# A change to a kernel

A Trainium2 kernel in raw Bass. Each change is traced through the code before it is run; then its result is given, and at the end why.

## The inputs

From the reference program:

~~~python
D_MODEL = 1024
BATCH = 1
SEQ = 1024
DEPTH = 2
ML_HEADS = 4
ML_DK = 64
ML_DV = 128
ML_CHUNK = 64
CONV_K = 4
GLA_HEADS = 4
GLA_DK = 64
GLA_DV = 128
GLA_CHUNK = 64
GLA_LOWRANK = 16
GLA_TAU = 16.0
ML_QK_W = ML_HEADS * ML_DK
ML_V_W = ML_HEADS * ML_DV
GLA_QK_W = GLA_HEADS * GLA_DK
GLA_V_W = GLA_HEADS * GLA_DV
AB_SPLITS = (2 * ML_QK_W, ML_V_W, ML_V_W, ML_HEADS, ML_HEADS, GLA_QK_W, GLA_QK_W, GLA_V_W, GLA_V_W, GLA_LOWRANK)
AB_IN = sum(AB_SPLITS)
AB_OUT = ML_V_W + GLA_V_W
SWA_Q_HEADS = 16
SWA_KV_HEADS = 2
SWA_HEAD_DIM = 64
SWA_GROUP = SWA_Q_HEADS // SWA_KV_HEADS
WINDOW = 128
ROT_DIM = SWA_HEAD_DIM // 4
ROPE_THETA = 500000.0
QKV_W = (SWA_Q_HEADS + 2 * SWA_KV_HEADS) * SWA_HEAD_DIM
N_GROUPS = 4
EXPERTS_PER_GROUP = 8
N_EXPERTS = N_GROUPS * EXPERTS_PER_GROUP
TOP_K = 2
D_FF_EXPERT = 512
MOE_BLOCK = 128
EPS = 1e-6
kernel_name = "hybrid_mlstm_gla_swa_hmoe"
F32 = jnp.float32
~~~

The reference program's inputs, by name, type and shape:

~~~text
x: float32 [1, 1024, 1024]
positions: int32 [1, 1024]
mix_norm: float32 [2, 1024]
ffn_norm: float32 [2, 1024]
final_norm: float32 [1024]
ab_w_in: float32 [1, 1024, 3096]
ab_conv_w: float32 [1, 4, 512]
ab_conv_b: float32 [1, 512]
ml_igate_b: float32 [1, 4]
ml_fgate_b: float32 [1, 4]
ml_head_norm: float32 [1, 512]
gla_w_lr_up: float32 [1, 16, 256]
gla_gate_b: float32 [1, 256]
gla_head_norm: float32 [1, 512]
ab_w_out: float32 [1, 1024, 1024]
swa_w_qkv: float32 [1, 1024, 1280]
swa_b_qkv: float32 [1, 1280]
swa_sinks: float32 [1, 16]
swa_w_o: float32 [1, 1024, 1024]
swa_b_o: float32 [1, 1024]
router_group_w: float32 [2, 1024, 4]
router_group_b: float32 [2, 4]
router_expert_w: float32 [2, 1024, 32]
router_expert_b: float32 [2, 32]
expert_w_gate: float32 [2, 32, 1024, 512]
expert_w_up: float32 [2, 32, 1024, 512]
expert_w_down: float32 [2, 32, 512, 1024]
~~~

## The kernel

This version passes the check below. Parts that the changes do not touch are left out, as marked.

~~~python
from contextlib import ExitStack
import concourse.bass as bass
from concourse import mybir
F32 = mybir.dt.float32
F32R = mybir.dt.float32r
I32 = mybir.dt.int32
U32 = mybir.dt.uint32
ALU = mybir.AluOpType
ACT = mybir.ActivationFunctionType
AX = mybir.AxisListType
ds = bass.ds
P = 128
BANK = 512
EPS = 1e-6
NEG = -1e30
ML_HEADS, GLA_HEADS, DK, DV = 4, 4, 64, 128
# ... lines 17 to 20 left out
Q_HEADS, KV_HEADS, HEAD_DIM, WINDOW = 16, 2, 64, 128
# ... lines 22 to 30 left out
class Memory:
    def __init__(self, nc, ctx, prefix, keeper=None):
        self.nc, self.ctx, self.prefix, self.sems = nc, ctx, prefix, []
        if keeper is None:
            ctx.callback(self.clear)
        else:
            self.sems = keeper.sems
    def clear(self):
        if self.sems:
            self.nc.clear_and_free_semaphores(self.sems)
            self.nc.all_engine_barrier()
    def sb(self, name, shape, dtype=F32):
        return self.ctx.enter_context(self.nc.sbuf_tensor(f"{self.prefix}_{name}", shape, dtype))
    def ps(self, name, shape, dtype=F32):
        return self.ctx.enter_context(self.nc.psum_tensor(f"{self.prefix}_{name}", shape, dtype))
    def sem(self, name):
        self.sems.append(self.nc.alloc_semaphore(f"{self.prefix}_{name}"))
        return self.sems[-1]
# ... lines 49 to 57 left out
    def __init__(self, mem):
        self.hot, self.top = mem.sb("hot", [P, 2, 2, N_EXPERTS]), mem.sb("top", [P, 2, 8])
        self.rows_u, self.rows_y = mem.sb("rows_u", [P, TABLE], I32), mem.sb("rows_y", [P, TABLE], I32)
        self.late, self.levels = mem.sb("late", [P, 2, 8]), mem.sb("levels", [1, 1], I32)
        small = mem.sb("choice", [P, 8])
        self.g_top, self.g_idx, self.idx, self.g_flags = small[:, 0:1], small[:, 1:2], small[:, 2:3], small[:, 4:8]
# ... lines 64 to 68 left out
        self.made, self.masked, self.flags = y[:, 0:256], y[:, 256:288], y[:, 288:320]
        self.reached, self.level = y[:, 320:338].rearrange("p (k l) -> p k l", k=2), y[:, 338:354].rearrange("p (k l) -> p k l", k=2)
        self.below, self.slot, self.place = y[:, 354:356], y[:, 356:358], y[:, 358:360]
# ... lines 72 to 97 left out
        last = v.memset(logits[:, 0, 4:36], 0.0)
    else:
        last = v.tensor_tensor(logits[:, t, 4:36], logits[:, t - 1, 4:36], R.both[:, t - 1], ALU.add)
# ... lines 101 to 121 left out
        last = v.tensor_scalar(R.slot_hot[:, k], c["iota"][:], R.slot[:, k:k + 1], None, ALU.is_equal)
# ... lines 123 to 125 left out
        last = mm(entered, R.slot_hot[:, k], R.block_hot[:, k].rearrange("p l n -> p (l n)"), start=(k == 0), stop=(k == 1))
# ... lines 127 to 140 left out
def make_tables(v, dve, R):
    v.tensor_scalar(R.none, R.made, 0.0, float(UNUSED + 1), ALU.is_equal, ALU.mult)
    dve.drain()
    v.scalar_tensor_tensor(R.table, R.made, -1.0, R.none, ALU.add, ALU.add)
    dve.drain()
    v.tensor_copy(R.rows_y[:], R.table)
    dve.drain()
# ... lines 148 to 154 stand in the diff
    w_gate, w_up = by_partition("expert_w_gate"), by_partition("expert_w_up")
    w_down = A["expert_w_down"][layer].rearrange("e (a k p) n -> e a p k n", p=P, a=2)
    with ExitStack() as ctx:
        mem = Memory(nc, ctx, f"exp{layer}", keeper)
        two = lambda name, shape, dt=F32: [mem.sb(f"{name}{j}", shape, dt) for j in range(2)]
# ... lines 160 to 165 stand in the diff
            last_parts = Memory(nc, under, f"exp{layer}l", keeper).sb("last_parts", [P, 1024])
        (last_hi, last_lo), hot = split_tensor(mem, "last", [P, 1024]), mem.sb("hot", [P, 8, P], F32R)
        hid_hi, hid_lo = split_tensor(mem, "hid", [P, 4, P])
        silu, hid = mem.sb("silu", [P, BANK]), mem.sb("hid", [P, BANK])
        rows_u, rows_y = R.rows_u, R.rows_y
        g_top, g_sum, g_shift, top = mem.sb("g_top", [P, 8]), mem.sb("g_sum", [P, 8]), mem.sb("g_shift", [P, 8, 4]), mem.sb("top", [P, 2, 8])
        late, w_last, token, tokens, w_slot = mem.sb("late", [P, 2, 8]), mem.sb("w_last", [P, 8]), mem.sb("token", [P, 1]), mem.sb("tokens", [P, 8]), mem.sb("w_slot", [P, 1])
# ... lines 173 to 185 stand in the diff
        loaded_count = lambda unit: (unit[0] * (UNITS // RAW) + (4 + unit[1]) // RAW + 1) * 16
        lo_count = lambda unit: unit[0] * (UNITS // SPLIT) + (4 + unit[1]) // SPLIT + 2
        done_count = lambda unit: number(unit) + 1 + SPLIT
# ... lines 189 to 212 left out
        def gpsimd(pool):
            pool.sem_inc(y_free, 1)
            def scatter(e):
                pool.wait_ge(y_copied, e + 2)
                pool.indirect_dma_start(y_rows, bass.IndirectOffsetOnAxis(ap=rows_y[:, e:e + 1], axis=0), y[e % 2][:], None,
                                        bounds_check=2047, oob_is_err=False).then_inc(scattered[e % 2], 16)
            def finish(e):
# ... lines 220 to 237 stand in the diff
                scatter(e)
                if e == 0:
                    pool.wait_ge(scattered[1], 16)
                    pool.sem_inc(y_free, 1)
                if e + 4 < E:
                    gather(e + 4)
                if e >= 1:
                    finish(e - 1)
            if not weighted:
                after.until_first_tile(pool)
                scatter(E - 1)
        def tensor(pe):
            pe.sem_inc(unit_done, SPLIT)
            pe.sem_inc(hid_turned_s, 1)
            def turn_x(e, j, pair):
                pe.wait_ge(gathered[j], 16 * pair + 16)
                for k in range(8):
                    last = nc.tensor.transpose(x_turned[:, k], x_rows[j][:, k * P:(k + 1) * P], c["ident"][:])
                last.then_inc(x_turned_s, 1)
            def multiply(unit, x_parts, k0, K, outs, first, last_unit):
                s = split_slot(unit)
                pe.wait_ge(lo_ready[s], lo_count(unit))
                w_hi, w_lo = (part[:].rearrange("p (k n) -> p k n", k=K) for part in split[s])
                hi, lo = x_parts
                for k in range(K):
                    for n, out in enumerate(outs):
                        cols = slice(n * BANK, (n + 1) * BANK)
                        for t, (x, w) in enumerate(((hi, w_hi), (hi, w_lo), (lo, w_hi))):
                            last = nc.tensor.matmul(out, x[:, k0 + k], w[:, k, cols], start=(first and k == 0 and t == 0),
                                                    stop=(last_unit and k == K - 1 and t == 2))
                last.then_inc(unit_done, 1)
            def gate_up(e, unit):
                pair, u = unit
                pe.wait_ge(x_cols_s, e + 1)
                pe.wait_ge(hid_ready, e + 1)
                for m, out in enumerate((gate_out, up_out)):
                    for half in range(2):
                        multiply((pair, u + 2 * m + half), (x_hi, x_lo), 4 * half, 4, [out[:]], half == 0, half == 1)
# ... lines 276 to 281 left out
            def turn_hid(e):
                pe.wait_ge(hid_ready, e + 2)
                for k in range(4):
                    last = nc.tensor.transpose(hid_turned[:, k], hid[:, k * P:(k + 1) * P], c["ident"][:])
                last.then_inc(hid_turned_s, 1)
            x_diag = [last_parts[:, half * BANK:(half + 1) * BANK] for half in range(2)]
            def spread_weights():
                pe.wait_ge(diag_made, 1)
                for half in range(2):
                    last = nc.tensor.matmul(y_out[:, half * BANK:(half + 1) * BANK], c["ones"][:],
# ... lines 292 to 300 stand in the diff
            with pe.Fori(0, last_pair) as pair:
# ... lines 302 to 311 left out
        def scalar(act):
            def make_hi(unit):
                act.wait_ge(raw_ready[raw_slot(unit)], loaded_count(unit))
                act.wait_ge(unit_done, number(unit) + 1)
                nc.scalar.activation(split[split_slot(unit)][0][:], raw[raw_slot(unit)][:], ACT.Copy).then_inc(hi_ready, 1)
            def x_high(e):
                act.wait_ge(x_turned_s, e + 1)
                nc.scalar.activation(x_hi[:], x_turned[:], ACT.Copy).then_inc(x_hi_s, 1)
            def silu_of(e, gate_unit):
                act.wait_ge(unit_done, done_count(gate_unit))
                act.wait_ge(hid_ready, e + 1)
                nc.scalar.activation(silu[:], gate_out[:], ACT.Silu).then_inc(silu_done, 1)
            def hid_high(e):
                act.wait_ge(hid_turned_s, e + 2)
                nc.scalar.activation(hid_hi[:], hid_turned[:], ACT.Copy).then_inc(hid_hi_s, 1)
            def copy_y(e, j, down_unit):
                act.wait_ge(unit_done, done_count(down_unit))
# ... lines 329 to 343 stand in the diff
            make_hi((-1, 14))
# ... lines 345 to 370 left out
        def vector(dve):
# ... lines 372 to 378 left out
            def x_low(e):
                dve.wait_ge(x_hi_s, e + 1)
                nc.vector.tensor_tensor(x_lo[:], x_turned[:], x_hi[:].bitcast(F32), ALU.subtract).then_inc(x_cols_s, 1)
            def silu_times_up(e, up_unit):
                dve.wait_ge(unit_done, done_count(up_unit))
                dve.wait_ge(silu_done, e + 1)
                dve.wait_ge(hid_turned_s, e + 1)
                nc.vector.tensor_tensor(hid[:], silu[:], up_out[:], ALU.mult).then_inc(hid_ready, 1)
            def hid_low(e):
# ... lines 388 to 395 stand in the diff
            dve.drain()
# ... lines 397 to 403 stand in the diff
            v.tensor_reduce(g_sum[:], g_shift[:], AX.X, ALU.add)
# ... lines 405 to 419 left out
                v.tensor_tensor(last_parts[:].rearrange("p (t n) -> p t n", t=8), bc(c["ident"][:], 1, 8), bc(w_last[:], 2, P), ALU.mult)\
# ... lines 421 to 483 left out
def experts_over(nc, keeper, c, A, layer, R, u_rows, y_rows):
    w_gate = A["expert_w_gate"][layer].rearrange("e (p k) n -> e p k n", p=P)
    w_up = A["expert_w_up"][layer].rearrange("e (p k) n -> e p k n", p=P)
    w_down = A["expert_w_down"][layer].rearrange("e (k p) n -> e p k n", p=P)
# ... lines 488 to 498 stand in the diff
        names = ("weights", "gathered", "x_turned_", "x_cols_", "multiplied", "silued", "hid_", "hid_turned_", "hid_cols_", "y_made", "y_copied", "scattered", "stored", "ended")
        s = {n: mem.sem(n) for n in names}
        def each_block(engine, body, first=None, last=None):
# ... lines 502 to 518 left out
        def gpsimd(pool):
            def clear():
                nc.gpsimd.memset(x_rows[:], 0.0)
                pool.sem_inc(s["stored"], 1)
                pool.drain()
            def end():
                pool.sem_inc(s["ended"], 1)
            def body(b, e):
                nc.gpsimd.tensor_copy(idx_u[:], R.rows_u[:, ds(b + E, 1)])
                pool.drain()
                pool.indirect_dma_start(x_rows[:], None, u_rows, bass.IndirectOffsetOnAxis(ap=idx_u[:], axis=0),
                                        bounds_check=1023, oob_is_err=False).then_inc(s["gathered"], 16)
                pool.wait_ge(s["y_copied"], b + 1)
                nc.gpsimd.tensor_copy(idx_y[:], R.rows_y[:, ds(b + E, 1)])
                pool.drain()
                pool.indirect_dma_start(y_rows, bass.IndirectOffsetOnAxis(ap=idx_y[:], axis=0), y[:], None,
                                        bounds_check=2047, oob_is_err=False).then_inc(s["scattered"], 16)
                pool.wait_ge(s["scattered"], 16 * b + 16)
                pool.sem_inc(s["stored"], 1)
            each_block(pool, body, clear, end)
# ... lines 539 to 543 left out
                    last = nc.tensor.transpose(x_turned[:, k], x_rows[:, k * P:(k + 1) * P], c["ident"][:])
# ... lines 545 to 553 left out
                    last = nc.tensor.transpose(hid_turned[:, k], hid[:, k * P:(k + 1) * P], c["ident"][:])
# ... lines 555 to 584 left out
def load_first_units(sp, A, layer, raw, raw_ready, slots=range(6)):
    for m, (name, e) in enumerate((("expert_w_gate", 0), ("expert_w_up", 0), ("expert_w_gate", 1))):
        src = A[name][layer, e].rearrange("(p a k) n -> a p k n", p=P, a=2)
        for half in range(2):
            s = 2 * m + half
# ... lines 590 to 600 stand in the diff
# ... lines 601 to 635 left out
    at, row_loads = 0, []
# ... lines 637 to 649 left out
    for layer in range(2):
# ... lines 651 to 653 left out
def fill_patterns(nc, c, pool):
# ... lines 655 to 660 left out
    down, up = ([[-1, P]], 1), ([[1, P]], -1)
# ... lines 662 to 670 left out
        part = c["swa_add"][:, slot]
# ... lines 672 to 679 left out
# ... lines 680 to 688 stand in the diff
            first = Memory(nc, under, "l0s")
# ... lines 690 to 696 left out
            first.sb("pad", [P, 8, 1024])
            w_raw = first.sb("w_raw", [P, 8, 1024])
        w_hi, w_lo = split_tensor(mem, "w", [P, 8, 1024])
# ... lines 700 to 710 left out
        gain_row, r_cols = mem.sb("gain_row", [P, 1024]), mem.sb("r_cols", [P, 8, P])
# ... lines 712 to 736 left out
        root, scale, square = mem.sb("root", [P, T]), mem.sb("scale", [P, T]), mem.sb("square", [P, DV])
        pairs = [mem.ps(f"pair{j}", [P, 1024]) for j in range(4)]
        bank = lambda n: pairs[n // 2][:, (n % 2) * BANK:(n % 2 + 1) * BANK]
        x_turned = [chunks(pairs[2 + j][:]) for j in range(2)]
        AB, C_, G24, G13 = (bank(n) for n in (4, 5, 6, 7))
# ... lines 742 to 747 stand in the diff
                 "u_hi_made", "u_lo_made", "small_made", "small_copied", "unit_hi_made", "unit_lo_made", "unit_done", "made", "taken", "gated",
                 "cleared", "if_turned", "if_made", "gates_log", "logf_made", "cum_made", "r_made", "diag_made", "z_made", "z_abs", "z_min", "z_logged",
# ... lines 750 to 752 left out
# ... lines 753 to 759 stand in the diff
# ... lines 760 to 767 left out
        place = lambda i: (i + 5) % UNITS
        taken_after = lambda n: n if n <= GATES else n - (VALUES - GATES)
        with nc.Block() as block:
# ... lines 771 to 836 left out
            def _(pool):
# ... lines 838 to 853 left out
                g.tensor_tensor(shifted[:].rearrange("p t h s -> p (t h) s"), bc(c["ident"][:], 1, 32),
                                bc(r[:].rearrange("p t h -> p (t h)"), 2, P), ALU.mult).then_inc(s["diag_made"], 1)
# ... lines 856 to 879 left out
# ... lines 880 to 885 stand in the diff
                pe.wait_ge(s["filled"], 1)
                def turn_x(t):
                    pe.wait_ge(s["rows_made"], t + 1)
                    if t >= 2:
                        pe.wait_ge(s["u_lo_made"], t - 1)
                    for k in range(8):
                        last = nc.tensor.transpose(x_turned[t % 2][:, k], rows[t % 2][:, k * P:(k + 1) * P], c["ident"][:])
                    last.then_inc(s["turned_u"], 1)
# ... lines 894 to 936 left out
                        last = nc.tensor.transpose(bank(5)[:, 8 * t:8 * t + 8], if_cols[:, span(t)], c["ident"][32:40, 32:40])
# ... lines 938 to 991 left out
                        nc.tensor.transpose(C_[:, a * P:(a + 1) * P], qk[:, 2 + a, span(t)], c["ident"][:])
                    for a in range(2):
                        last = nc.tensor.transpose(C_[:, 256 + a * P:256 + (a + 1) * P], k_end[t % 2][:, a], c["ident"][:])
# ... lines 995 to 998 left out
                        last = nc.tensor.transpose(AB[:, head * P:(head + 1) * P], prob[:, head * P:(head + 1) * P], c["ident"][:])
# ... lines 1000 to 1060 left out
                        last = nc.tensor.transpose(Q_[:, (k % 4) * P:(k % 4 + 1) * P], h[:, u, k * P:(k + 1) * P], c["ident"][:])
# ... lines 1062 to 1074 left out
                def turn_rows(u, half):
                    pe.wait_ge(s["h_made"], 2 * u + half + 1)
                    if half == 0:
                        if u >= 1:
                            pe.wait_ge(s["logits_made"], u)
                    elif u + 1 < T:
                        pe.wait_ge(s["o_lo_made"], 2 * u + 4)
                    else:
                        pe.wait_ge(s["r_cols_made"], 2 * u + 1)
# ... lines 1084 to 1096 stand in the diff
                def enter(t, dst):
                    pe.wait_ge(s["marked"], t + 1)
                    enter_tokens(mm, R, dst).then_inc(s["entered"], 1)
# ... lines 1100 to 1102 left out
                def between(t, part):
# ... lines 1104 to 1114 left out
                    elif part == 1:
                        if late:
# ... lines 1117 to 1122 stand in the diff
                    elif part == 3:
# ... lines 1124 to 1126 left out
                            turn_rows(u - 1, 1)
# ... lines 1128 to 1134 stand in the diff
                            enter(u - 3, entered)
                    elif part == 4:
# ... lines 1137 to 1223 left out
            def _(act):
# ... lines 1225 to 1401 left out
                for t in range(T + 3):
# ... lines 1403 to 1425 left out
                    if t < T:
# ... lines 1427 to 1432 stand in the diff
                flat = lambda x: x[:].rearrange("p t h -> p (t h)")
# ... lines 1434 to 1538 left out
                v.tensor_tensor(r[:], if_rows[:, :, 0:4], bcum[:], ALU.subtract).then_inc(s["r_made"], 1)
# ... lines 1540 to 1672 left out
                def normed_rows(u):
                    if u == 0:
                        dve.wait_ge(s["gain_ready"], 16)
                    by_chunk = lambda x: x.rearrange("p (q k) -> p k q", k=8)
                    v.scalar_tensor_tensor(chunks(slots[:, u % SLOTS]), by_chunk(h[:, u]), scale[:, u:u + 1], by_chunk(gain_row[:]), ALU.mult, ALU.mult)\
                        .then_inc(s["r_rows_made"], 1)
                def take_logits(u):
                    dve.wait_ge(s["r_done"], u + 1)
                    if 1 <= u < T - 1:
# ... lines 1682 to 1688 stand in the diff
                        last = take_entries(v, R, u - 2, entered)
                    last.then_inc(s["logits_made"], 1)
                    dve.drain()
                    choose_experts(v, dve, c, R, logits, u).then_inc(s["chosen"], 1)
# ... lines 1693 to 1708 left out
                for t in range(T + 3):
# ... lines 1710 to 1730 left out
                    if t == 2:
                        for k in range(4, 8):
# ... lines 1733 to 1740 stand in the diff
# ... lines 1741 to 1746 left out
                    if 1 <= w < T - 1:
                        mark_places(v, dve, c, R, w - 1).then_inc(s["marked"], 1)
                    if t + 1 < T:
                        probabilities(t + 1)
# ... lines 1751 to 1764 stand in the diff
    LAST = GROUPS * T
# ... lines 1766 to 1771 stand in the diff
            o_hi, o_lo = split_tensor(first, "o", [P, 8, P])
        mem = Memory(nc, ctx, "l1", keeper)
# ... lines 1774 to 1779 left out
        w_hi = mem.sb("w_hi", [P, 8, 1024], F32R)
# ... lines 1781 to 1788 left out
        mem.sb("pad", [P, 256])
# ... lines 1790 to 1799 left out
        root, scale, neg_sinks = mem.sb("root", [P, T]), mem.sb("scale", [P, T]), mem.sb("neg_sinks", [P, Q_HEADS])
# ... lines 1801 to 1810 left out
        r_cols = chunks(bias_o)
        turned = mem.ps("turned", [P, 8, P])
# ... lines 1813 to 1815 left out
# ... lines 1816 to 1828 stand in the diff
# ... lines 1829 to 1927 left out
        def gpsimd(pool):
# ... lines 1929 to 1950 left out
            for t in range(T):
# ... lines 1952 to 1956 left out
# ... lines 1957 to 1962 stand in the diff
# ... lines 1963 to 1965 left out
                    last = nc.tensor.transpose(turned[:, k], h[:, t, k * P:(k + 1) * P], c["ident"][:])
# ... lines 1967 to 2009 left out
                    last = nc.tensor.transpose(turned[:, k], q[:, 0, k * P:(k + 1) * P], c["ident"][:])
# ... lines 2011 to 2015 left out
                nc.tensor.transpose(dst, q[:, t, n_q:n_qk], c["ident"][:]).then_inc(s["k_turned"], 1)
# ... lines 2017 to 2044 left out
                        last = nc.tensor.transpose(turned[:, 2 * i + b if n else i], p_of[:, i, b], c["ident"][:])
# ... lines 2046 to 2078 left out
                    last = nc.tensor.transpose(Q_[:, (k % 4) * P:(k % 4 + 1) * P], q[:, u, k * P:(k + 1) * P], c["ident"][:])
# ... lines 2080 to 2093 left out
            def turn_rows(u, half):
                pe.wait_ge(s["h_made"], 2 * u + half + 1)
                if half == 0:
                    if u >= 1:
                        pe.wait_ge(s["logits_made"], u)
                elif u + 1 < T:
                    pe.wait_ge(s["o_lo_made"], 2 * u + 4)
                else:
                    pe.wait_ge(s["r_cols_made"], 2 * u + 1)
# ... lines 2103 to 2115 stand in the diff
            def enter(t, dst):
                pe.wait_ge(s["marked"], t + 1)
                enter_tokens(nc.tensor.matmul, R, dst).then_inc(s["entered"], 1)
# ... lines 2119 to 2121 left out
            def between(n, g, late):
# ... lines 2123 to 2133 left out
                elif (g, late) == (0, 1):
                    if more:
# ... lines 2136 to 2141 stand in the diff
                elif (g, late) == (1, 1):
# ... lines 2143 to 2149 left out
                elif (g, late) == (2, 1):
# ... lines 2151 to 2157 stand in the diff
                        enter(u - 3, entered)
# ... lines 2159 to 2199 left out
        def scalar(act):
# ... lines 2201 to 2266 left out
            for n in range(T + 3):
                u, w = n - 2, n - 3
                for g in range(GROUPS):
# ... lines 2270 to 2282 left out
                    if g == 1 and 0 <= w < T:
# ... lines 2284 to 2289 stand in the diff
                dve.wait_ge(s["sines"], 1)
# ... lines 2291 to 2376 left out
            def normed_rows(u):
                if u == 0:
                    dve.wait_ge(s["gain_ready"], 16)
                by_chunk = lambda x: x.rearrange("p (q k) -> p k q", k=8)
                v.scalar_tensor_tensor(chunks(r_rows[u]), by_chunk(h[:, u]), scale[:, u:u + 1], by_chunk(row_a[:, 0:1024]), ALU.mult, ALU.mult)\
                    .then_inc(s["r_rows_made"], 1)
            def take_logits(u):
                dve.wait_ge(s["r_made"], u + 1)
                if 1 <= u < T - 1:
# ... lines 2386 to 2392 stand in the diff
                    last = take_entries(v, R, u - 2, entered)
                last.then_inc(s["logits_made"], 1)
                dve.drain()
                choose_experts(v, dve, c, R, logits, u).then_inc(s["chosen"], 1)
# ... lines 2397 to 2432 left out
            for n in range(T + 3):
                u, w = n - 2, n - 3
                for g in range(GROUPS):
# ... lines 2436 to 2442 left out
                    if g < 2 and 0 <= u < T:
# ... lines 2444 to 2450 stand in the diff
                    if n < T:
# ... lines 2452 to 2460 left out
                    if g == 3 and 1 <= w < T - 1:
# ... lines 2462 to 2474 stand in the diff
    T, ACC, both = 8, 4, (2, 4, 6)
    with ExitStack() as ctx:
        mem = Memory(nc, ctx, "finish", keeper)
        y = [mem.sb(f"y{j}", [P, 2, 1024]) for j in range(6)]
        diag, gain, junk = mem.sb("diag", [P, T, 2, P]), mem.sb("gain", [P, 1024]), mem.sb("junk", [P, 1024])
        scale, root = mem.sb("scale", [P, T]), mem.sb("root", [P, T])
        mem.sb("pad", [P, 3 * 4096 - 2 * T])
# ... lines 2482 to 2484 left out
        diag_made, summed, combined, rooted, gain_ready, made, stored = (
            mem.sem(x) for x in ("diag_made", "summed", "combined", "rooted", "gain_ready", "made", "stored"))
# ... lines 2487 to 2500 left out
        def gpsimd(pool):
            before.until_last_rows(pool)
# ... lines 2503 to 2562 left out
    S.sync, S.gpsimd, S.tensor, S.scalar, S.vector, S.sync_early, S.scalar_early, S.vector_early = sync, gpsimd, tensor, scalar, vector, sync_early, scalar_early, vector_early
def program(nc, A, out):
    u_rows = nc.dram_tensor("u_rows", (1024, 1024), F32, kind="Internal").ap()
    gate_rows = nc.dram_tensor("gate_rows", (1024, 1024), F32, kind="Internal").ap()
    y_rows = nc.dram_tensor("y_rows", (2048, 1024), F32, kind="Internal").ap()
    with ExitStack() as ctx:
        mem = Memory(nc, ctx, "base")
        h = mem.sb("h", [P, 8, 1024])
# ... lines 2571 to 2589 stand in the diff
        "ml_head_norm", "gla_w_lr_up", "gla_gate_b", "gla_head_norm", "ab_w_out", "swa_w_qkv", "swa_b_qkv", "swa_sinks", "swa_w_o",
# ... lines 2591 to 2606 left out
~~~

## The check

Each version is built for the chip and then run in the instruction-level simulator with its race detector on. The run must end, and the outputs must be finite and agree with the reference within bounds. A version can fail by a data race, a semaphore race, a deadlock, NaN or inf, wrong values, a read of memory that it has not written, or a refusal by the build. The simulator fills memory that was never written with NaN and refuses most reads of bytes that still belong to an earlier tile.

## Change 1, to the kernel above

~~~diff
--- before.py
+++ after.py
@@ -148,7 +148,22 @@
     return v.tensor_scalar(R.rows_u[:], R.rows_y[:], 1, None, ALU.logical_shift_right)
 def split_tensor(mem, name, shape):
     return mem.sb(f"{name}_hi", shape, F32R), mem.sb(f"{name}_lo", shape, F32R)
-def experts(nc, keeper, c, A, layer, R, logits, weight, u_rows, y_rows, raw, raw_ready, over, after):
+class FirstExpert:
+    def __init__(self, mem, layer):
+        self.hi_ready = mem.sem(f"first{layer}_hi_ready")
+        self.gathered = [mem.sem(f"first{layer}_gathered{j}") for j in range(2)]
+    def place(self, nc, layer, keeper):
+        with ExitStack() as under:
+            mem = Memory(nc, under, f"first{layer}", keeper)
+            mem.sb("ring", [P, 6 * 2048])
+            self.w_hi = []
+            for u in range(2):
+                self.w_hi.append(mem.sb(f"w{u}_hi", [P, 2048], F32R))
+                if u == 0:
+                    mem.sb("w0_lo", [P, 2048], F32R)
+            mem.sb("pad", [P, 5 * 2048])
+            self.x_rows = [mem.sb(f"x_rows{j}", [P, 1024]) for j in range(2)]
+def experts(nc, keeper, c, A, layer, R, logits, weight, u_rows, y_rows, raw, raw_ready, over, after, ahead):
     E, UNITS, RAW, SPLIT = N_EXPERTS, 12, len(raw), 4
     last_pair = E // 2 - 1
     by_partition = lambda name: A[name][layer].rearrange("e (p a k) n -> e a p k n", p=P, a=2)
@@ -160,6 +175,8 @@
         split = [split_tensor(mem, f"w{s}", [P, 2048]) for s in range(SPLIT)]
         x_rows = two("x_rows", [P, 1024])
         x_hi, x_lo = split_tensor(mem, "x", [P, 8, P])
+        split = [(ahead.w_hi[u] if u < 2 else hi, lo) for u, (hi, lo) in enumerate(split)]
+        x_rows = ahead.x_rows
         weighted, tiles = layer == 1, 8 if layer == 1 else 1
         y = two("y", [P, 1024])
         with ExitStack() as under:
@@ -173,13 +190,15 @@
         x_turned = mem.ps("x_turned", [P, 8, P])
         gate_out, up_out = mem.ps("gate_out", [P, BANK]), mem.ps("up_out", [P, BANK])
         hid_turned, y_out = mem.ps("hid_turned", [P, 4, P]), mem.ps("y_out", [P, 1024])
+        first_turned, first_hi, first_lo = (mem.sem(x) for x in ("first_turned", "first_hi", "first_lo"))
         zeroed, shifted, powered, diag_made, spread = (mem.sem(x) for x in ("zeroed", "shifted", "powered", "diag_made", "spread"))
         last_hi_made, last_made = mem.sem("last_hi_made"), mem.sem("last_made")
-        gathered, scattered = ([mem.sem(f"{name}{j}") for j in range(2)] for name in ("gathered", "scattered"))
+        gathered, scattered = ahead.gathered, [mem.sem(f"scattered{j}") for j in range(2)]
         lo_ready = [mem.sem(f"lo_ready{s}") for s in range(SPLIT)]
-        hi_ready, unit_done, x_turned_s, x_hi_s, x_cols_s, silu_done, hid_ready, hid_turned_s, hid_hi_s, hid_cols_s, y_copied, y_free = (
-            mem.sem(x) for x in ("hi_ready", "unit_done", "x_turned", "x_hi", "x_cols", "silu_done", "hid_ready",
+        unit_done, x_turned_s, x_hi_s, x_cols_s, silu_done, hid_ready, hid_turned_s, hid_hi_s, hid_cols_s, y_copied, y_free = (
+            mem.sem(x) for x in ("unit_done", "x_turned", "x_hi", "x_cols", "silu_done", "hid_ready",
                                  "hid_turned", "hid_hi", "hid_cols", "y_copied", "y_free"))
+        hi_ready = ahead.hi_ready
         number = lambda unit: unit[0] * UNITS + (4 + unit[1])
         raw_slot = lambda unit: (4 + unit[1]) % RAW
         split_slot = lambda unit: (4 + unit[1]) % SPLIT
@@ -220,18 +239,15 @@
                 pool.wait_ge(scattered[e % 2], 16 * (e // 2) + 16 + 16 * (e % 2))
                 pool.sem_inc(y_free, 1)
             def gather(e):
-                if e < 2:
-                    pool.wait_ge(zeroed, e + 1)
-                else:
+                if e >= 2:
                     pool.wait_ge(x_turned_s, e - 1)
                 pool.indirect_dma_start(x_rows[e % 2][:], None, u_rows, bass.IndirectOffsetOnAxis(ap=rows_u[:, e:e + 1], axis=0),
                                         bounds_check=1023, oob_is_err=False).then_inc(gathered[e % 2], 16)
-            gather(0)
             gather(1)
-            pool.wait_ge(zeroed, 3)
+            over.gpsimd(pool)
+            pool.wait_ge(zeroed, 1)
             pool.indirect_dma_start(y_rows, bass.IndirectOffsetOnAxis(ap=rows_y[:, E - 1:E], axis=0), y[1][:], None,
                                     bounds_check=2047, oob_is_err=False).then_inc(scattered[1], 16)
-            over.gpsimd(pool)
             gather(2)
             gather(3)
             for e in range(E - 1):
@@ -292,9 +308,19 @@
                                             x_diag[half], start=True, stop=True)
                 last.then_inc(spread, 1)
             over.tensor(pe)
-            turn_x(0, 0, 0)
-            gate_up(0, (-1, 8))
-            turn_x(1, 1, 0)
+            pe.wait_ge(gathered[0], 16)
+            for half in range(2):
+                for k in range(4 * half, 4 * half + 4):
+                    last = nc.tensor.transpose(x_turned[:, k], x_rows[0][:, k * P:(k + 1) * P], c["ident"][:])
+                last.then_inc((first_turned, x_turned_s)[half], 1)
+            pe.wait_ge(hid_ready, 1)
+            for m, out in enumerate((gate_out, up_out)):
+                for half in range(2):
+                    if m == 0:
+                        pe.wait_ge((first_lo, x_cols_s)[half], 1)
+                    elif half == 1:
+                        turn_x(1, 1, 0)
+                    multiply((-1, 8 + 2 * m + half), (x_hi, x_lo), 4 * half, 4, [out[:]], half == 0, half == 1)
             turn_hid(0)
             if weighted:
                 spread_weights()
@@ -329,15 +355,16 @@
                 act.wait_ge(y_free, e + 1)
                 nc.scalar.activation(y[j][:], y_out[:], ACT.Copy).then_inc(y_copied, 1)
             over.scalar(act)
-            make_hi((-1, 8))
-            make_hi((-1, 9))
             act.wait_ge(shifted, 1)
             nc.scalar.activation(g_shift[:], g_shift[:], ACT.Exp)
             nc.scalar.activation(top[:, 1], top[:, 1], ACT.Exp).then_inc(powered, 1)
-            x_high(0)
+            for half, (turned, done) in enumerate(((first_turned, first_hi), (x_turned_s, x_hi_s))):
+                act.wait_ge(turned, 1)
+                nc.scalar.activation(x_hi[:, 4 * half:4 * half + 4], x_turned[:, 4 * half:4 * half + 4], ACT.Copy).then_inc(done, 1)
             for u in range(10, 13):
                 make_hi((-1, u))
             silu_of(0, (-1, 9))
+            act.wait_ge(unit_done, done_count((-1, 11)))
             x_high(1)
             make_hi((-1, 13))
             hid_high(0)
@@ -388,8 +415,6 @@
                 dve.wait_ge(hid_hi_s, e + 1)
                 nc.vector.tensor_tensor(hid_lo[:], hid_turned[:], hid_hi[:].bitcast(F32), ALU.subtract).then_inc(hid_cols_s, 1)
             v = nc.vector
-            for x in (x_rows[0], x_rows[1], y[1]):
-                v.memset(x[:], 0.0).then_inc(zeroed, 1)
             over.vector(dve)
             v.tensor_reduce(g_top[:], logits[:, :, 0:4], AX.X, ALU.max)
             v.tensor_tensor(top[:, 1], R.top[:, 1], R.top[:, 0], ALU.subtract)
@@ -397,7 +422,11 @@
             v.tensor_tensor(g_shift[:], logits[:, :, 0:4], bc(g_top[:], 2, 4), ALU.subtract).then_inc(shifted, 1)
             make_lo((-1, 8))
             make_lo((-1, 9))
-            x_low(0)
+            for half, (made, done) in enumerate(((first_hi, first_lo), (x_hi_s, x_cols_s))):
+                part = slice(4 * half, 4 * half + 4)
+                dve.wait_ge(made, 1)
+                v.tensor_tensor(x_lo[:, part], x_turned[:, part], x_hi[:, part].bitcast(F32), ALU.subtract).then_inc(done, 1)
+            v.memset(y[1][:], 0.0).then_inc(zeroed, 1)
             make_lo((-1, 10))
             make_lo((-1, 11))
             dve.wait_ge(powered, 1)
@@ -488,11 +517,12 @@
     E = N_EXPERTS
     with ExitStack() as ctx:
         mem = Memory(nc, ctx, f"over{layer}", keeper)
-        gate, up, down = mem.sb("gate", [P, 8, BANK]), mem.sb("up", [P, 8, BANK]), mem.sb("down", [P, 4, 1024])
+        mem.sb("first", [P, 3 * 2048])
         x_rows, x_cols = mem.sb("x_rows", [P, 1024]), mem.sb("x_cols", [P, 8, P])
         silu, hid, y = mem.sb("silu", [P, BANK]), mem.sb("hid", [P, BANK]), mem.sb("y", [P, 1024])
-        mem.sb("pad", [P, 2048])
-        hid_cols = mem.sb("hid_cols", [P, 4, P])
+        up, hid_cols = mem.sb("up", [P, 8, BANK]), mem.sb("hid_cols", [P, 4, P])
+        mem.sb("pad", [P, 7 * BANK])
+        gate, down = mem.sb("gate", [P, 8, BANK]), mem.sb("down", [P, 4, 1024])
         idx_u, idx_y = mem.sb("idx_u", [P, 1], I32), mem.sb("idx_y", [P, 1], I32)
         x_turned, gate_out, up_out = mem.ps("x_turned", [P, 8, P]), mem.ps("gate_out", [P, BANK]), mem.ps("up_out", [P, BANK])
         hid_turned, y_out = mem.ps("hid_turned", [P, 4, P]), mem.ps("y_out", [P, 1024])
@@ -590,11 +620,11 @@
             if s not in slots:
                 continue
             sp.dma_start(raw[s][:].rearrange("p (k n) -> p k n", k=4), src[half]).then_inc(raw_ready[s], 16)
-def moe(nc, keeper, c, A, layer, R, logits, weight, u_rows, y_rows, raw, raw_ready, after):
+def moe(nc, keeper, c, A, layer, R, logits, weight, u_rows, y_rows, raw, raw_ready, after, ahead):
     with ExitStack() as ctx:
         Memory(nc, ctx, f"ring{layer}").sb("raw", [P, len(raw), 2048])
         over = experts_over(nc, keeper, c, A, layer, R, u_rows, y_rows)
-        return experts(nc, keeper, c, A, layer, R, logits, weight, u_rows, y_rows, raw, raw_ready, over, after)
+        return experts(nc, keeper, c, A, layer, R, logits, weight, u_rows, y_rows, raw, raw_ready, over, after, ahead)
 def run_both(nc, first, second):
     with nc.Block() as block:
         @block.sync
@@ -680,9 +710,10 @@
     for k in range(2):
         nc.gpsimd.tensor_scalar(c["value"][:, k], c["token2"][:], float(1 + k), None, ALU.add)
     pool.drain()
-def layer0(nc, c, A, h, row_loads, const_loads, logits, router, gate_rows, u_rows, R, raw_ring, ring_ready):
+def layer0(nc, c, A, h, row_loads, const_loads, logits, router, gate_rows, u_rows, R, raw_ring, ring_ready, ahead):
     T, SLOTS, RAW, UNITS = 8, 3, 3, 9
     with ExitStack() as ctx:
+        ahead.place(nc, 0, None)
         mem = Memory(nc, ctx, "l0")
         arena = mem.sb("arena", [P, 4 * (CONV_K - 1 + 1024) + 4096])
         with ExitStack() as under:
@@ -742,6 +773,7 @@
         P_, Q_ = bank(2), bank(3)
         ranks, entered = Q_[:, 64:64 + N_EXPERTS], Q_[:, 128:128 + TABLE]
         last_ranks, before_last, last_entered, counted = AB[:, 0:N_EXPERTS], AB[:, 64:64 + TABLE], C_[:, 0:TABLE], G13[:, 0:N_EXPERTS]
+        last_logits = bank(0)[:, 0:36]
         inter_of = lambda t: pairs[1 if t == 0 else 0][:, 0:720].rearrange("p (h n) -> p h n", h=4)
         U_of = lambda t: pairs[1 if t == 0 else 0][:, 700:700 + 2 * (DV + 1)].rearrange("p (a n) -> p a n", a=2)
         names = ("rows_ready", "consts_ready", "filled", "by_channel_turned", "by_channel_made", "small_ready", "small_split", "rooted", "rows_made", "turned_u",
@@ -753,7 +785,7 @@
                  "states_even", "states_made", "s_odd_made", "s_even_made", "ml_made", "comb_made", "state_made", "gla_even", "gla_made", "gla_copied",
                  "ml_scaled", "shifts_made", "spread_done", "rstd_made", "rows_scaled", "rows_gated", "w_hi_made", "w_lo_made", "gain_ready", "router_ready",
                  "o_turned", "o_hi_made", "o_lo_made", "o_made", "h_made", "h_rooted", "r_rows_made", "r_turned", "r_cols_made", "r_done",
-                 "router_scaled", "logits_made", "chosen", "ranked", "marked", "entered", "counted")
+                 "router_scaled", "logits_made", "chosen", "ranked", "marked", "entered", "counted", "tabled")
         s = {n: mem.sem(n) for n in names}
         x_ready, raw_ready, w_ready, gates_ready, x_back, stored, gates_kept = ([mem.sem(f"{n}{j}") for j in range(k)] for n, k in (
             ("x_ready", T), ("raw_ready", RAW), ("w_ready", T), ("gates_ready", SLOTS), ("x_back", SLOTS), ("stored", SLOTS), ("gates_kept", 2)))
@@ -880,6 +912,16 @@
                 g.tensor_tensor(router[:], router[:], bc(c["ffn_gain0"], 2, 36), ALU.mult).then_inc(s["router_scaled"], 1)
                 for t in range(3, T):
                     end_keys(t)
+                pool.wait_ge(s["o_made"], 2 * T)
+                g.memset(ahead.x_rows[0][:], 0.0)
+                pool.wait_ge(stored[0], 48)
+                g.memset(ahead.x_rows[1][:], 0.0)
+                pool.drain()
+                pool.wait_ge(s["tabled"], 1)
+                pool.wait_ge(stored[1], 48)
+                pool.wait_ge(stored[2], 32)
+                pool.indirect_dma_start(ahead.x_rows[0][:], None, u_rows, bass.IndirectOffsetOnAxis(ap=R.rows_u[:, 0:1], axis=0),
+                                        bounds_check=1023, oob_is_err=False).then_inc(ahead.gathered[0], 16)
             @block.tensor
             def _(pe):
                 mm = nc.tensor.matmul
@@ -1084,13 +1126,15 @@
                     for k in range(4 * half, 4 * half + 4):
                         last = nc.tensor.transpose(Q_[:, (k % 4) * P:(k % 4 + 1) * P], h[:, u, k * P:(k + 1) * P], c["ident"][:])
                     last.then_inc(s["r_turned"], 1)
-                def route_product(u):
-                    pe.wait_ge(s["r_cols_made"], 2 * u + 2)
+                def route_product(u, part=range(8)):
                     if u == 0:
                         pe.wait_ge(s["router_scaled"], 1)
-                    for k in range(8):
-                        last = mm(Q_[:, 0:36], r_cols[:, k], router[:, k], start=(k == 0), stop=(k == 7))
-                    last.then_inc(s["r_done"], 1)
+                    for k in part:
+                        if k % 4 == 0:
+                            pe.wait_ge(s["r_cols_made"], 2 * u + (2 if u + 1 < T else k // 4 + 1))
+                        last = mm(Q_[:, 0:36] if u + 1 < T else last_logits, r_cols[:, k], router[:, k], start=(k == 0), stop=(k == 7))
+                    if k == 7:
+                        last.then_inc(s["r_done"], 1)
                 def rank(t, dst):
                     pe.wait_ge(s["chosen"], t + 1)
                     rank_tokens(mm, c, R, logits, t, dst).then_inc(s["ranked"], 1)
@@ -1117,6 +1161,8 @@
                             project_out(u - 1, 1, 7, 8)
                         if here:
                             turn_out(u, 0)
+                        if t == T + 2:
+                            route_product(T - 1, range(4))
                     elif part == 2:
                         if here:
                             turn_out(u, 1)
@@ -1128,7 +1174,7 @@
                         if here:
                             project_out(u, 0, 2, 4)
                         if late:
-                            route_product(u - 1)
+                            route_product(u - 1, range(8) if u < T else range(4, 8))
                         if 1 <= u - 1 < T - 1:
                             rank(u - 2, ranks)
                         if 2 <= u - 1 < T - 1:
@@ -1427,6 +1473,10 @@
                         squares(t)
                     if 0 <= u < T:
                         router_cols(u, 0)
+                act.wait_ge(s["o_made"], 2 * T)
+                for u in range(2):
+                    act.wait_ge(ring_ready[u], 16)
+                    a.activation(ahead.w_hi[u][:], raw_ring[u][:], ACT.Copy).then_inc(ahead.hi_ready, 1)
             @block.vector
             def _(dve):
                 v = nc.vector
@@ -1682,7 +1732,7 @@
                         dve.wait_ge(s["ranked"], u)
                     if 2 <= u < T - 1:
                         dve.wait_ge(s["entered"], u - 1)
-                    last = v.scalar_tensor_tensor(logits[:, u], Q_[:, 0:36], scale[:, u:u + 1], c["router_b"][:, 0], ALU.mult, ALU.add)
+                    last = v.scalar_tensor_tensor(logits[:, u], Q_[:, 0:36] if u + 1 < T else last_logits, scale[:, u:u + 1], c["router_b"][:, 0], ALU.mult, ALU.add)
                     if 1 <= u < T - 1:
                         last = take_ranks(v, R, u - 1, ranks)
                     if 2 <= u < T - 1:
@@ -1733,8 +1783,7 @@
                             w_low(k)
                     if 0 <= w < T:
                         scale_of(w)
-                        if w < T - 1:
-                            normed_rows(w)
+                        normed_rows(w)
                         take_logits(w)
                     if 0 <= u < T:
                         residual(u, 0)
@@ -1751,14 +1800,13 @@
                         mask_att(t + 1)
                     if t == 1:
                         gate_rows_of(0)
-                normed_rows(T - 1)
                 take_late_entries(T - 2)
                 place_late(T - 1)
                 dve.wait_ge(s["counted"], 1)
                 take_levels(v, dve, c, R, counted)
                 take_late_entries(T - 1)
-                make_tables(v, dve, R)
-def layer1(nc, keeper, before, c, A, h, weight, y_rows, logits, router, u_rows, R, raw_ring, ring_ready, S):
+                make_tables(v, dve, R).then_inc(s["tabled"], 1)
+def layer1(nc, keeper, before, c, A, h, weight, y_rows, logits, router, u_rows, R, raw_ring, ring_ready, S, ahead):
     n_q, n_kv, half = Q_HEADS * HEAD_DIM, KV_HEADS * HEAD_DIM, ROT // 2
     n_qk, n_heads = n_q + n_kv, Q_HEADS + KV_HEADS
     GROUPS, PER, T = 4, 4, 8
@@ -1766,6 +1814,7 @@
     OUT = PER * HEAD_DIM
     W_O_AT = range(3, 11)
     with ExitStack() as ctx:
+        ahead.place(nc, 1, keeper)
         with ExitStack() as under:
             first = Memory(nc, under, "l1o", keeper)
             first.sb("before", [P, 5 * 2048])
@@ -1816,13 +1865,14 @@
         scores, out, product, Q_ = wide[0][:, 0:2 * BANK], wide[0][:, 2 * BANK:], wide[1][:, 0:2 * BANK], wide[1][:, 2 * BANK:]
         four = lambda x: x.rearrange("p (k n) -> p k n", k=4)
         logit_out, ranks, entered = Q_[:, 0:36], Q_[:, 64:64 + N_EXPERTS], Q_[:, 128:128 + TABLE]
+        last_logits = turned[:, 0, 0:36]
         last_ranks, before_last, last_entered, counted = scores[:, 0:N_EXPERTS], scores[:, 64:64 + TABLE], scores[:, BANK:BANK + TABLE], out[:, 0:N_EXPERTS]
         names = ("pos_ready", "bias_ready", "bias_o_ready", "kv_ready", "router_ready", "gain_ready", "reduced", "sines", "tables",
                  "rows_in", "last_in", "combined", "rooted", "u_turned", "hi_made", "f_made", "lo_made", "kv_scaled", "w_hi_made", "w_split",
                  "qkv_made", "taken", "cleared", "rotated", "h_biased", "k_turned", "keys_made", "q_turned", "q_copied",
                  "scored", "masked_made", "tops_made", "prob_made", "prob_turned", "prob_copied", "out_ready", "out_taken", "q_next",
                  "o_turned", "o_hi_made", "o_lo_made", "o_made", "h_made", "h_rooted", "r_rows_made", "r_turned", "r_cols_made",
-                 "r_made", "router_scaled", "logits_made", "chosen", "ranked", "marked", "entered", "counted")
+                 "r_made", "router_scaled", "logits_made", "chosen", "ranked", "marked", "entered", "counted", "tabled")
         s = {n: mem.sem(n) for n in names}
         w_ready, y_ready, stored = ([mem.sem(f"{n}{j}") for j in range(k)] for n, k in (("w_ready", 4), ("y_ready", 3), ("stored", 3)))
         w_in, w_o = A["swa_w_qkv"][0].rearrange("(k p) n -> p k n", p=P), A["swa_w_o"][0].rearrange("(k p) n -> p k n", p=P)
@@ -1957,6 +2007,16 @@
                 g.tensor_tensor(h[:, t], h[:, t], bias_o, ALU.add).then_inc(s["h_biased"], 1)
             pool.wait_ge(s["router_ready"], 32)
             g.tensor_tensor(router[:], router[:], bc(c["ffn_gain1"], 2, 36), ALU.mult).then_inc(s["router_scaled"], 1)
+            pool.wait_ge(s["o_made"], 2 * T)
+            pool.wait_ge(stored[2], 32)
+            g.memset(ahead.x_rows[0][:], 0.0)
+            pool.wait_ge(stored[0], 48)
+            g.memset(ahead.x_rows[1][:], 0.0)
+            pool.drain()
+            pool.wait_ge(s["tabled"], 1)
+            pool.wait_ge(stored[1], 48)
+            pool.indirect_dma_start(ahead.x_rows[0][:], None, u_rows, bass.IndirectOffsetOnAxis(ap=R.rows_u[:, 0:1], axis=0),
+                                    bounds_check=1023, oob_is_err=False).then_inc(ahead.gathered[0], 16)
         def tensor(pe):
             def turn_u(t):
                 pe.wait_ge(s["combined"], t + 1)
@@ -2103,13 +2163,15 @@
                 for k in range(4 * half, 4 * half + 4):
                     last = nc.tensor.transpose(Q_[:, (k % 4) * P:(k % 4 + 1) * P], h[:, u, k * P:(k + 1) * P], c["ident"][:])
                 last.then_inc(s["r_turned"], 1)
-            def route_product(u):
-                pe.wait_ge(s["r_cols_made"], 2 * u + 2)
+            def route_product(u, part=range(8)):
                 if u == 0:
                     pe.wait_ge(s["router_scaled"], 1)
-                for k in range(8):
-                    last = nc.tensor.matmul(logit_out, r_cols[:, k], router[:, k], start=(k == 0), stop=(k == 7))
-                last.then_inc(s["r_made"], 1)
+                for k in part:
+                    if k % 4 == 0:
+                        pe.wait_ge(s["r_cols_made"], 2 * u + (2 if u + 1 < T else k // 4 + 1))
+                    last = nc.tensor.matmul(logit_out if u + 1 < T else last_logits, r_cols[:, k], router[:, k], start=(k == 0), stop=(k == 7))
+                if k == 7:
+                    last.then_inc(s["r_made"], 1)
             def rank(t, dst):
                 pe.wait_ge(s["chosen"], t + 1)
                 rank_tokens(nc.tensor.matmul, c, R, logits, t, dst).then_inc(s["ranked"], 1)
@@ -2136,6 +2198,8 @@
                         project_out(u - 1, 1, 6, 8)
                     if here:
                         turn_out(u, 0)
+                    if n == T + 2:
+                        route_product(T - 1, range(4))
                 elif (g, late) == (1, 0):
                     if here:
                         turn_out(u, 1)
@@ -2151,7 +2215,7 @@
                     if here:
                         project_out(u, 0, 4, 6)
                     if more:
-                        route_product(u - 1)
+                        route_product(u - 1, range(8) if u < T else range(4, 8))
                     if 1 <= u - 1 < T - 1:
                         rank(u - 2, ranks)
                     if 2 <= u - 1 < T - 1:
@@ -2284,6 +2348,10 @@
                         h_root(w)
                     if G in W_O_AT:
                         w_o_high(W_O_AT.index(G))
+            act.wait_ge(s["o_made"], 2 * T)
+            for u in range(2):
+                act.wait_ge(ring_ready[u], 16)
+                a.activation(ahead.w_hi[u][:], raw_ring[u][:], ACT.Copy).then_inc(ahead.hi_ready, 1)
         def vector(dve):
             v = nc.vector
             def cosines():
@@ -2386,7 +2454,7 @@
                     dve.wait_ge(s["ranked"], u)
                 if 2 <= u < T - 1:
                     dve.wait_ge(s["entered"], u - 1)
-                last = v.scalar_tensor_tensor(logits[:, u], logit_out, scale[:, u:u + 1], c["router_b"][:, 1], ALU.mult, ALU.add)
+                last = v.scalar_tensor_tensor(logits[:, u], logit_out if u + 1 < T else last_logits, scale[:, u:u + 1], c["router_b"][:, 1], ALU.mult, ALU.add)
                 if 1 <= u < T - 1:
                     last = take_ranks(v, R, u - 1, ranks)
                 if 2 <= u < T - 1:
@@ -2444,7 +2512,6 @@
                         out_low(u, g)
                     if g == 2 and 0 <= w < T:
                         h_scale(w)
-                    if g == 2 and 0 <= w < T - 1:
                         normed_rows(w)
                     if g == 3 and 0 <= u < T:
                         residual(u, 0)
@@ -2462,13 +2529,12 @@
                         mark_places(v, dve, c, R, w - 1).then_inc(s["marked"], 1)
                     if G in W_O_AT:
                         w_o_low(W_O_AT.index(G))
-            normed_rows(T - 1)
             take_late_entries(T - 2)
             place_late(T - 1)
             dve.wait_ge(s["counted"], 1)
             take_levels(v, dve, c, R, counted)
             take_late_entries(T - 1)
-            make_tables(v, dve, R)
+            make_tables(v, dve, R).then_inc(s["tabled"], 1)
     S.sync, S.gpsimd, S.tensor, S.scalar, S.vector, S.sync_early, S.scalar_early, S.vector_early = sync, gpsimd, tensor, scalar, vector, sync_early, scalar_early, vector_early
     S.until_first_tile = until_first_tile
 def finish(nc, keeper, before, c, A, h, weight, y_rows, out, S):
@@ -2571,19 +2637,20 @@
         logits, router, weight = mem.sb("logits", [P, 8, 36]), mem.sb("router", [P, 8, 36]), mem.sb("weight", [P, 2, 8])
         R = Routing(mem)
         c, row_loads, const_loads = make_constants(nc, mem, A)
+        ahead = [FirstExpert(mem, layer) for layer in range(2)]
         ring_ready = [[mem.sem(f"ring{layer}_ready{j}") for j in range(6)] for layer in range(2)]
         with ExitStack() as under:
             ring = Memory(nc, under, "ring")
             raw = [ring.sb(f"raw{j}", [P, 2048]) for j in range(6)]
-        layer0(nc, c, A, h, row_loads, const_loads, logits, router, gate_rows, u_rows, R, raw, ring_ready[0])
+        layer0(nc, c, A, h, row_loads, const_loads, logits, router, gate_rows, u_rows, R, raw, ring_ready[0], ahead[0])
         with ExitStack() as life:
             keeper, second = Memory(nc, life, "mid"), Stage()
-            first = moe(nc, keeper, c, A, 0, R, logits, weight, u_rows, y_rows, raw, ring_ready[0], second)
-            layer1(nc, keeper, first, c, A, h, weight, y_rows, logits, router, u_rows, R, raw, ring_ready[1], second)
+            first = moe(nc, keeper, c, A, 0, R, logits, weight, u_rows, y_rows, raw, ring_ready[0], second, ahead[0])
+            layer1(nc, keeper, first, c, A, h, weight, y_rows, logits, router, u_rows, R, raw, ring_ready[1], second, ahead[1])
             run_both(nc, first, second)
         with ExitStack() as life:
             keeper, second = Memory(nc, life, "end"), Stage()
-            first = moe(nc, keeper, c, A, 1, R, logits, weight, u_rows, y_rows, raw, ring_ready[1], second)
+            first = moe(nc, keeper, c, A, 1, R, logits, weight, u_rows, y_rows, raw, ring_ready[1], second, ahead[1])
             finish(nc, keeper, first, c, A, h, weight, y_rows, out, second)
             run_both(nc, first, second)
 _INS = ["x", "positions", "mix_norm", "ffn_norm", "final_norm", "ab_w_in", "ab_conv_w", "ab_conv_b", "ml_igate_b", "ml_fgate_b",
~~~

### Trace

1. Diff, in order.
 - `FirstExpert`: per layer, semaphores `hi_ready` and `gathered[0..1]` from the base memory; `place` names addresses for two `w_hi` and two `x_rows`.
 - `experts`: takes these in place of its own; new `first_turned`, `first_hi`, `first_lo`; pool order, PE prologue, act prologue and DVE prologue rewritten.
 - `experts_over`: SBUF order changed.
 - `moe`, `program`: pass `ahead`.
 - `layer0` and `layer1`: pool clears `x_rows` and issues gather 0; act makes two `w_hi`; the last tile's logits go to `last_logits` and its product is split in halves; `normed_rows(T - 1)` moves into the loop; `tabled` is added.

2. Do the placed addresses equal those of `experts`? In floats from the ring's base: `ring` 0..12288, `w0_hi` to 14336, `w0_lo` to 16384, `w1_hi` to 18432, pad 5*2048 to 28672, `x_rows` to 30720. In `moe` the ring is `[P, 6, 2048]`, then `w0_hi`, `w0_lo`, `w1_hi`, then `w1_lo`, `w2_hi`, `w2_lo`, `w3_hi`, `w3_lo` (five of 2048), then `x_rows0` and `x_rows1`. Equal. Both start after the base memory, and the keeper holds only semaphores.

3. Does the overflow code destroy what is prepared? From the ring's end: `first` 0..6144 covers `w0_hi`, `w0_lo`, `w1_hi`. `x_rows`, `x_cols`, `silu`, `hid`, `y` end at 10240, `up` at 14336, `hid_cols` at 14848, pad 3584 at 18432. The prepared `x_rows` occupy 16384..18432, inside the pad. `gate` and `down` take 18432..26624, over `x_hi` through `hid_lo`. The prepared bytes survive.

4. `y[1]` at 21504..22528 now lies under `gate`. Its memset moves from before `over.vector` to after the x-low halves. Is it ordered after the overflow matmuls? DVE waits `first_hi`, act waits `first_turned`, and PE raises that after `over.tensor`. Closed. Pool waits `zeroed` 1 after its own overflow work; the single remaining memset gives exactly 1.

5. `make_lo((-1, 9))` writes `w1_lo`, 6144..8192, the overflow `x_rows` and `x_cols`. Formerly act's `hi_ready` came after `over.scalar`; now it is already up, so only `over.vector` stands before it. The DVE overflow body and `each_block` are left out. A completed block's chain runs gather, transpose, columns, products, y, which would put the reads earlier. Whether DVE has waited far enough, or whether `clear` can run without blocks, is not printed. A residual risk.

6. Counts. `loaded_count((-1, 8))` is -2+2+1=1, so 16; for unit 9 also 16. Raw slots are 12%6=0 and 13%6=1, split slots 0 and 1: the early copies use `raw_ring[u]` and `w_hi[u]` after `ring_ready[u]` 16. `number` gives 0 and 1, and the old `unit_done` waits were met by the initial 4. `hi_ready` reaches 2 before the block, and `make_hi((-1, 10))` brings 3. No reset comes between, as the base memory owns it.

7. The expert prologue. PE waits `gathered[0]` 16, transposes k 0..3 with `first_turned`, and k 4..7 with `x_turned_s` 1. Act copies half 0 then half 1, `x_hi_s` reaches 1. DVE subtracts, `x_cols_s` reaches 1. PE units 8 and 9 wait `first_lo` and `x_cols_s` respectively; units 10 and 11 follow in PE order. `x_turned` spans two banks, one half each, so PE writes of half 1 do not meet act's read of half 0. Act's read of half 1 and DVE's of half 0 are in different banks too.

8. Can `turn_x(1, 1, 0)`, now before unit 11, overwrite live data? `x_turned` was last read by DVE, and PE has passed `x_cols_s` 1. Then act could overwrite `x_hi` while unit 11 reads it. The added `act.wait_ge(unit_done, done_count((-1, 11)))` is 3+1+4=8, the four units plus 4. That closes it; `x_low(1)` follows `x_hi_s` 2.

9. Is there a cycle? Act needs `shifted`, which DVE raises before its lo work; DVE needs `powered`, which act raises before the x halves. Pool's `gather(1)` precedes everything, so `turn_x(1)` can go. Unit 12's hi needs `unit_done` 5, from unit 8, whose lo and x are made already. No cycle. `gather(2)` waits `x_turned_s` 1, raised after both halves of `x_rows[0]` are read.

10. The early gather. Pool memsets both `x_rows`, drains, waits `tabled` and the stores. Tiles 0,3,6 give 48, tiles 1,4,7 give 48, tiles 2,5 give 32; all three counts are reached before `u_rows` is read. The Trainium skill says a DMA semaphore means landed data only at the full count, which these are. `tabled` rides on the last table op. The memset at layer 0's `x_rows[0]` waits only `o_made` 16; what `layer0` keeps there is left out.

11. Early `w_hi` in layer 0: arena is 4*1027+4096=8204 floats and `shifted` 4096 more, so `w_hi` is about 12304..20496 and `w_lo` up to about 28688. The new tile at 16384..18432 lies in those weights, and so does the one at 12288..14336 but for its first floats, the end of `shifted`; the weights' last PE readers are counted by `o_made` 16, and before that PE has waited for `prob_made` 8, which follows the last read of `shifted`. Closed.

12. Split product, u=7. First half at T+2 waits `r_cols_made` 15; `route_product(u - 1, range(4, 8))` waits 16 and alone increments. Between the halves `turn_rows(7, 1)` writes `Q_`; the open sum is in `bank(0)`, another bank, so its written-bits survive. In layer 1 it is in `turned`, whose readers PE has passed before the last projection (`o_lo_made`). Could 15 never arrive? Act runs `router_cols(7, 0)` at t=9, and the later half-1 transpose already demanded 15. `take_logits(7)` reads `last_logits`, matching. The layer 0 projection's output bank is unprinted.

13. `normed_rows(T - 1)` now goes before `take_logits(T - 1)`, after `scale_of`, which makes its scale. Tile 7's slot 1 was tile 4's; the store wait for reuse is not in the printed function, and the loop serves tiles 3 to 6 from the same place. Layer 1 is alike, its buffer map left out.

14. Semaphores: six more in the base, one per layer, three for three in `experts`. Operands are F32 and F32R copies of forms already used; pool touches only SBUF.

15. Forecast: no certain fault. Riskiest are the `w_hi` and `x_rows` writes into memory of the running layer, closed for the weights by `o_made` 16 and for the rows by the store counts, as far as printed. A data race in the hidden overflow or slot lines is the main alternative.

Verdict before the run: it passes the check (chance of passing: 71 in 100).

### Result

The version passed the check. It also gave the right result on a Trainium2 chip.

## Why change 1 passed

A near version read memory that it had not written, or went out of bounds:

~~~text
RuntimeError: Attempt to read data for sbuf tensor exp0_w0_hi (id: 120) accessed memory that's potentially conflicting with
  - first0_w0_hi (line 43, 
~~~

From that version to this one:

~~~diff
--- before.py
+++ after.py
@@ -176,4 +176,6 @@
         x_rows = two("x_rows", [P, 1024])
         x_hi, x_lo = split_tensor(mem, "x", [P, 8, P])
+        split = [(ahead.w_hi[u] if u < 2 else hi, lo) for u, (hi, lo) in enumerate(split)]
+        x_rows = ahead.x_rows
         weighted, tiles = layer == 1, 8 if layer == 1 else 1
         y = two("y", [P, 1024])
~~~

The change writes data under one set of tensors and needs it later in `experts`. `layer0` writes `ahead.w_hi[u]` from `raw_ring[u]`, and Pool clears and gathers into `ahead.x_rows`. `experts` still allocates its own `w0_hi`, `w1_hi` and `x_rows` at the same offsets. In floats from the ring's base, `w0_hi` starts at 12288, `w1_hi` at 16384 and `x_rows` at 28672, by both layouts.

Equal addresses do not satisfy the check. It follows which tensor wrote the bytes and refuses most reads under another name. This rule comes from the check's text and the message.

The near version lacks `split = [(ahead.w_hi[u] if u < 2 else hi, lo) ...]` and `x_rows = ahead.x_rows`. Its experts therefore read `exp0_w0_hi` while the bytes belonged to `first0_w0_hi`, and the message names that pair. The reading instruction is not named; likely it is DVE's low-part subtraction or PE's first product. On a chip the bytes would be the same; that was not run.

The bytes must also survive the overflow code. There `first` covers 0..6144 from the ring's end and is never used, and the pad at 14848..18432 covers the early rows at 16384..18432. Inside `layer0`, `pool.wait_ge(s["o_made"], 2 * T)` and the same wait on act hold the early writes back.

The trace in hindsight. The forecast was right. Steps 2 and 3 gave part of the ground: the placed offsets match and the overflow tiles spare the prepared bytes. Steps 1 to 14 hold as far as the code is printed. Step 15 says too much when it calls the rows closed by the store counts: in `layer0` the memset of `ahead.x_rows[0]` waits for `o_made` alone, as step 10 says, and the first store wait comes after it. Step 2 rested on equal addresses and did not ask under which name the experts read; step 1 noted only that `experts` takes the new tensors "in place of its own", and step 6 paired the copies with `w_hi`. The ownership rule that the near run shows was thus not tested. Steps 5, 10, 12 and 13 leaned on left-out lines: the overflow body, the tenant of `x_rows[0]`, the projection's bank and the slot reuse. The simulator's pass found no fault there in the run made, and the chip gave the right result in its run; neither shows the left-out waits themselves.

To carry over. When a stage fills a buffer before the code that owns it is allocated, check both that the offsets agree and that the later reads go through the very handle that was written, since this simulator refuses most reads of the same bytes under another tensor's name.
